# Start-up of the kernel: which queue loads the first activation tiles and gains, and which engine makes the first weight half

A Trainium2 kernel in raw Bass, reviewed for correctness before it was run.

## The reference

~~~python
import math
import jax, jax.numpy as jnp
from jax import lax
import numpy as np
D_MODEL = 1024
BATCH = 1
SEQ = 512
DEPTH = 2
CHUNK = 64
N_MIXERS = 2
EPS = 1e-6
MLA_HEADS = 8
QK_NOPE = 128
QK_ROPE = 64
V_HEAD = 128
Q_LORA = 384
KV_LORA = 256
ROPE_THETA = 10000.0
Q_BLOCK = 128
SSM_WIDTH = D_MODEL
SSM_GROUP = 16
SSM_GROUPS = SSM_WIDTH // SSM_GROUP
SSM_STATE = 64
DT_MIN = 1e-3
DT_MAX = 1e-1
D_FF = 2816
CONV_W = 3
N_MLA_LAYERS = (DEPTH + 1) // 2
N_SSM_LAYERS = DEPTH // 2
kernel_name = "hybrid_mla_s5_convffn_stream_encoder"
def rmsnorm(x, g):
    xf = x.astype(jnp.float32)
    y = xf * lax.rsqrt(jnp.mean(xf * xf, axis=-1, keepdims=True) + EPS)
    return (y * g.astype(jnp.float32)).astype(x.dtype)
def rope_tables(positions):
    inv = 1.0 / (ROPE_THETA ** (jnp.arange(0, QK_ROPE, 2, dtype=jnp.float32) / QK_ROPE))
    ang = positions.astype(jnp.float32)[..., None] * inv
    return jnp.cos(ang), jnp.sin(ang)
def apply_rope(x, cos, sin):
    xf = x.astype(jnp.float32)
    x1, x2 = jnp.split(xf, 2, axis=-1)
    return jnp.concatenate([x1 * cos - x2 * sin, x1 * sin + x2 * cos], axis=-1).astype(x.dtype)
def mla_mixer(h, cos, sin, w_a, g_q, g_kv, w_uq, w_ukv, w_o):
    B, S, _ = h.shape
    H = MLA_HEADS
    a = h @ w_a
    c_q, c_kv, k_rope = jnp.split(a, [Q_LORA, Q_LORA + KV_LORA], axis=-1)
    q = (rmsnorm(c_q, g_q) @ w_uq).reshape(B, S, H, QK_NOPE + QK_ROPE)
    q_nope = q[..., :QK_NOPE]
    q_rope = apply_rope(q[..., QK_NOPE:], cos[:, :, None, :], sin[:, :, None, :])
    k_rope = apply_rope(k_rope, cos, sin)
    kv = (rmsnorm(c_kv, g_kv) @ w_ukv).reshape(B, S, H, QK_NOPE + V_HEAD)
    k_nope = kv[..., :QK_NOPE]
    v = kv[..., QK_NOPE:]
    scale = (QK_NOPE + QK_ROPE) ** -0.5
    nb = S // Q_BLOCK
    key_chunk = jnp.arange(S) // CHUNK
    def block(args):
        qn, qr, i = args
        s = (jnp.einsum('bqhd,bkhd->bhqk', qn, k_nope)
             + jnp.einsum('bqhr,bkr->bhqk', qr, k_rope)).astype(jnp.float32) * scale
        q_chunk = (i * Q_BLOCK + jnp.arange(Q_BLOCK)) // CHUNK
        mask = key_chunk[None, :] <= q_chunk[:, None]
        s = jnp.where(mask[None, None], s, -jnp.inf)
        p = jax.nn.softmax(s, axis=-1).astype(v.dtype)
        return jnp.einsum('bhqk,bkhd->bqhd', p, v)
    qn_b = q_nope.reshape(B, nb, Q_BLOCK, H, QK_NOPE).transpose(1, 0, 2, 3, 4)
    qr_b = q_rope.reshape(B, nb, Q_BLOCK, H, QK_ROPE).transpose(1, 0, 2, 3, 4)
    o = lax.map(block, (qn_b, qr_b, jnp.arange(nb)))
    o = o.transpose(1, 0, 2, 3, 4).reshape(B, S, H * V_HEAD)
    return o @ w_o
def s5_mixer(h, w_in, lam_re, lam_im, log_dt, b_re, b_im, c_re, c_im, d_skip, w_glu):
    B, S, _ = h.shape
    G, P, C = SSM_GROUPS, SSM_STATE, SSM_GROUP
    u = (h @ w_in).astype(jnp.float32).reshape(B, S, G, C)
    dt = jnp.exp(log_dt.astype(jnp.float32))[:, None]
    lr = lam_re.astype(jnp.float32)
    li = lam_im.astype(jnp.float32)
    mag = jnp.exp(lr * dt)
    ar = mag * jnp.cos(li * dt)
    ai = mag * jnp.sin(li * dt)
    den = lr * lr + li * li
    nr = ar - 1.0
    coef_r = (nr * lr + ai * li) / den
    coef_i = (ai * lr - nr * li) / den
    br = b_re.astype(jnp.float32)
    bi = b_im.astype(jnp.float32)
    bbar_r = coef_r[..., None] * br - coef_i[..., None] * bi
    bbar_i = coef_r[..., None] * bi + coef_i[..., None] * br
    bu_r = jnp.einsum('bsgc,gpc->bsgp', u, bbar_r)
    bu_i = jnp.einsum('bsgc,gpc->bsgp', u, bbar_i)
    a_r = jnp.broadcast_to(ar, bu_r.shape)
    a_i = jnp.broadcast_to(ai, bu_i.shape)
    def combine(e1, e2):
        a1r, a1i, b1r, b1i = e1
        a2r, a2i, b2r, b2i = e2
        return (a2r * a1r - a2i * a1i,
                a2r * a1i + a2i * a1r,
                a2r * b1r - a2i * b1i + b2r,
                a2r * b1i + a2i * b1r + b2i)
    _, _, xr, xi = lax.associative_scan(combine, (a_r, a_i, bu_r, bu_i), axis=1)
    y = (jnp.einsum('bsgp,gcp->bsgc', xr, c_re.astype(jnp.float32))
         - jnp.einsum('bsgp,gcp->bsgc', xi, c_im.astype(jnp.float32)))
    y = y.reshape(B, S, SSM_WIDTH) + d_skip.astype(jnp.float32) * u.reshape(B, S, SSM_WIDTH)
    y = jax.nn.gelu(y).astype(h.dtype)
    val, gate = jnp.split(y @ w_glu, 2, axis=-1)
    return val * jax.nn.sigmoid(gate)
def conv_ffn(h, w_up, conv_w, conv_b, w_down):
    up = h @ w_up
    up = lax.conv_general_dilated(up, conv_w[:, None, :], window_strides=(1,),
                                  padding=[(CONV_W - 1, 0)],
                                  dimension_numbers=('NWC', 'WIO', 'NWC'),
                                  feature_group_count=2 * D_FF) + conv_b
    val, gate = jnp.split(up, 2, axis=-1)
    return (jax.nn.silu(gate) * val) @ w_down
def setup_inputs(seed: int = 0) -> dict:
    key = jax.random.key(seed)
    ks = iter(jax.random.split(key, 32))
    f32 = jnp.float32
    def nrm(shape, fan_in):
        return jax.random.normal(next(ks), shape, f32) * (fan_in ** -0.5)
    def gain(shape):
        return 1.0 + 0.02 * jax.random.normal(next(ks), shape, f32)
    Lm, Ls = N_MLA_LAYERS, N_SSM_LAYERS
    G, P, C = SSM_GROUPS, SSM_STATE, SSM_GROUP
    x = jax.random.normal(next(ks), (BATCH, SEQ, D_MODEL), f32)
    offset = jax.random.randint(next(ks), (BATCH, 1), 0, 4096, dtype=jnp.int32)
    positions = (offset + jnp.arange(SEQ, dtype=jnp.int32)[None, :]).astype(jnp.int32)
    mla_w_a = nrm((Lm, D_MODEL, Q_LORA + KV_LORA + QK_ROPE), D_MODEL)
    mla_g_q = gain((Lm, Q_LORA))
    mla_g_kv = gain((Lm, KV_LORA))
    mla_w_uq = nrm((Lm, Q_LORA, MLA_HEADS * (QK_NOPE + QK_ROPE)), Q_LORA)
    mla_w_ukv = nrm((Lm, KV_LORA, MLA_HEADS * (QK_NOPE + V_HEAD)), KV_LORA)
    mla_w_o = nrm((Lm, MLA_HEADS * V_HEAD, D_MODEL), MLA_HEADS * V_HEAD)
    ssm_w_in = nrm((Ls, D_MODEL, SSM_WIDTH), D_MODEL)
    ssm_lambda_re = -0.5 + 0.02 * jax.random.normal(next(ks), (Ls, G, P), f32)
    ssm_lambda_im = math.pi * jnp.arange(P, dtype=f32)[None, None, :] + 0.02 * jax.random.normal(next(ks), (Ls, G, P), f32)
    ssm_log_dt = jax.random.uniform(next(ks), (Ls, G), f32, math.log(DT_MIN), math.log(DT_MAX))
    ssm_b_re = nrm((Ls, G, P, C), 2 * C)
    ssm_b_im = nrm((Ls, G, P, C), 2 * C)
    ssm_c_re = nrm((Ls, G, C, P), 2 * P)
    ssm_c_im = nrm((Ls, G, C, P), 2 * P)
    ssm_d = jax.random.normal(next(ks), (Ls, SSM_WIDTH), f32)
    ssm_w_glu = nrm((Ls, SSM_WIDTH, 2 * D_MODEL), SSM_WIDTH)
    ffn_w_up = nrm((DEPTH, D_MODEL, 2 * D_FF), D_MODEL)
    ffn_conv_w = nrm((DEPTH, CONV_W, 2 * D_FF), CONV_W)
    ffn_conv_b = 0.02 * jax.random.normal(next(ks), (DEPTH, 2 * D_FF), f32)
    ffn_w_down = nrm((DEPTH, D_FF, D_MODEL), D_FF)
    g_mix = gain((DEPTH, D_MODEL))
    g_ffn = gain((DEPTH, D_MODEL))
    g_final = gain((D_MODEL,))
    return {"x": x, "positions": positions,
            "mla_w_a": mla_w_a, "mla_g_q": mla_g_q, "mla_g_kv": mla_g_kv,
            "mla_w_uq": mla_w_uq, "mla_w_ukv": mla_w_ukv, "mla_w_o": mla_w_o,
            "ssm_w_in": ssm_w_in, "ssm_lambda_re": ssm_lambda_re, "ssm_lambda_im": ssm_lambda_im,
            "ssm_log_dt": ssm_log_dt, "ssm_b_re": ssm_b_re, "ssm_b_im": ssm_b_im,
            "ssm_c_re": ssm_c_re, "ssm_c_im": ssm_c_im, "ssm_d": ssm_d, "ssm_w_glu": ssm_w_glu,
            "ffn_w_up": ffn_w_up, "ffn_conv_w": ffn_conv_w, "ffn_conv_b": ffn_conv_b,
            "ffn_w_down": ffn_w_down, "g_mix": g_mix, "g_ffn": g_ffn, "g_final": g_final}
def reference(x, positions, mla_w_a, mla_g_q, mla_g_kv, mla_w_uq, mla_w_ukv, mla_w_o,
              ssm_w_in, ssm_lambda_re, ssm_lambda_im, ssm_log_dt, ssm_b_re, ssm_b_im,
              ssm_c_re, ssm_c_im, ssm_d, ssm_w_glu, ffn_w_up, ffn_conv_w, ffn_conv_b,
              ffn_w_down, g_mix, g_ffn, g_final):
    cos, sin = rope_tables(positions)
    h = x
    for i in range(DEPTH):
        hn = rmsnorm(h, g_mix[i])
        j = i // N_MIXERS
        if i % N_MIXERS == 0:
            mix = mla_mixer(hn, cos, sin, mla_w_a[j], mla_g_q[j], mla_g_kv[j],
                            mla_w_uq[j], mla_w_ukv[j], mla_w_o[j])
        else:
            mix = s5_mixer(hn, ssm_w_in[j], ssm_lambda_re[j], ssm_lambda_im[j], ssm_log_dt[j],
                           ssm_b_re[j], ssm_b_im[j], ssm_c_re[j], ssm_c_im[j], ssm_d[j], ssm_w_glu[j])
        h = h + mix
        h = h + conv_ffn(rmsnorm(h, g_ffn[i]), ffn_w_up[i], ffn_conv_w[i], ffn_conv_b[i], ffn_w_down[i])
    return rmsnorm(h, g_final)
_drawn_inputs = setup_inputs
def setup_inputs(seed=0):
    import zlib
    import numpy as np
    out = dict(_drawn_inputs(seed))
    spreads = {}
    factors = {'mla_g_q': 8.0,
     'mla_g_kv': 8.0,
     'ssm_lambda_re': 64.0,
     'ssm_lambda_im': 18.665,
     'ssm_log_dt': 18.87,
     'ssm_b_re': 34.616,
     'ssm_b_im': 34.68,
     'ssm_c_re': 34.352,
     'ssm_c_im': 34.544,
     'ffn_conv_b': 2.787,
     'g_mix': 6.66,
     'g_ffn': 2.762,
     'g_final': 8.128}
    for name, (base, spread) in spreads.items():
        noise = np.random.default_rng([zlib.crc32(name.encode()), seed]).standard_normal(out[name].shape)
        drawn = base * np.exp(spread * noise) if base else spread * noise
        out[name] = __import__('jax').numpy.asarray(drawn.astype(out[name].dtype))
    for name, factor in factors.items():
        out[name] = (out[name] * factor).astype(out[name].dtype)
    return out
~~~

## The kernel before

This version passed the check below.

Parts that the change does not touch are left out, as marked.

~~~python
from contextlib import ExitStack
import numpy as np
import concourse.bass as bass
from concourse import mybir
P = 128
D, S, DEPTH = 1024, 512, 2
KD = D // P
TT = S // P
EPS = 1e-6
CHUNK = 64
HEADS, NOPE, ROPE, VH = 8, 128, 64, 128
Q_LORA, KV_LORA = 384, 256
KQ, KKV = Q_LORA // P, KV_LORA // P
SCALE = float(NOPE + ROPE) ** -0.5
THETA = 10000.0
D_FF = 2816
NF = D_FF // P
THIRDS = [(0, 8), (8, 8), (16, 6)]
G, PS, C = 64, 64, 16
NQ = G // 2
LQ = S // 64
NK = S // LQ
NJ = KD
GJ = 2 * NQ // NJ
QJ = GJ // 2
RW = 2
RH = 3
TWO_PI = 2.0 * np.pi
MAGIC = 12582912.0
# ... lines 30 to 32 left out
PI_IN = 3.1415925
NEG = -2.0 ** 126
ALU = mybir.AluOpType
ACT = mybir.ActivationFunctionType
AX = mybir.AxisListType
F32 = mybir.dt.float32
FR = mybir.dt.float32r
I32 = mybir.dt.int32
PHASES = [("wa", 6, 8), ("ukv", 4, 8), ("uq", 6, 6), ("wo", 8, 8)]
# ... lines 42 to 46 left out
BLOCKS = {n: b for n, b, _ in PHASES}
UNITS = {n: u for n, _, u in PHASES}
FIRST = {}
PHASE_OF = []
# ... lines 51 to 55 left out
NBLOCKS = _b
NWA, NUNIT_BLOCKS = 6, 10
def nth(b):
    return b + 1 if b < NWA else b + 1 - NUNIT_BLOCKS
WA_READ = {0: 1, 1: 2, 5: 3, 2: 4, 3: 5, 4: 6}
QUNITS = [("r", 0), ("n", 0), ("n", 1), ("r", 1), ("n", 2), ("n", 3), ("r", 2), ("n", 4), ("n", 5), ("r", 3), ("n", 6),
          ("n", 7)]
NUNITS = 2 * HEADS + len(QUNITS)
UNIT_BANK = [(0, 1, 5)[_u % 3] for _u in range(18)] + [(4, 0, 1, 5)[_u % 4] for _u in range(4)] + [0, 1, 0, 1, 0, 1]
UNIT_IN = {0: 24, 2: 25, 4: 26, 6: 27}
# ... lines 66 to 69 left out
UNIT_READ = {}
# ... lines 71 to 75 left out
UNIT_END = {FIRST["ukv"]: 7, FIRST["ukv"] + 1: 8, FIRST["ukv"] + 2: 15, FIRST["ukv"] + 3: 16}
# ... lines 77 to 93 left out
BANK = [_bank(b) for b in range(NBLOCKS)]
# ... lines 95 to 106 left out
NORMS = ["x", "kv", "q", "n_wo", "n_dn02", "n_glu", "n_dn12"]
SQ_END = {"x": 8, "kv": 8 + KKV, "q": 13, "n_wo": 21, "n_dn02": 29, "n_glu": 37, "n_dn12": 45}
WIDTH = {"q": Q_LORA, "kv": KV_LORA}
FFN0 = range(FIRST["wo"], FIRST["win"])
MAT_OPS = 12
OPS_AT = {}
MAT_AT = {}
SPILL_AT = {}
# ... lines 115 to 130 left out
SWAP_AT = {FIRST["uq"] + 1: 0, FIRST["uq"] + 4: 1, FIRST["uq"] + 5: 2, FIRST["wo"]: 3, FIRST["wo"] + 1: 4}
PLACE_FREE = {3: 1, 5: 2, 7: 4}
LAGS_AT = {2: 4, 3: 3, 5: 5, 6: 7}
assert _i == MAT_OPS * NJ and len(MAT_AT) == NJ and len(SPILL_AT) == 2 * NJ
TURN_PIECES = [(2, 0, NQ), (4, 0, NQ), (8, 0, NQ), (16, 0, NQ), (32, 0, NQ // 2), (32, NQ // 2, NQ // 2)]
TURN_AT = {_b: _n for _n, _b in enumerate([FIRST[_p] + _c for _p in ("dn00", "dn01") for _c in range(1, 7)])}
assert len(TURN_AT) == 2 * len(TURN_PIECES) and all(any(_o % 3 == 0 for _o in OPS_AT[_b]) for _b in TURN_AT)
def build(nc, d):
    ctx = ExitStack()
    with ctx:
# ... lines 141 to 149 left out
        def sem(name):
            return ctx.enter_context(nc.semaphore(name))
        X = keep("X", [P, KD, S])
        g_at = base[0]
        GH = keep("GH", [P, KD, S], FR)
        GL = keep("GL", [P, KD, S], FR)
        ah_at = base[0]
        AH = keep("AH", [P, KD, S], FR)
        al_at = base[0]
        AL = keep("AL", [P, KD, S], FR)
        RAW = [keep(f"RAW{i}", [P, 8 * P]) for i in range(RW)]
        WH = [keep(f"WH{i}", [P, 8 * P], FR) for i in range(RH)]
        WL = [keep(f"WL{i}", [P, 8 * P], FR) for i in range(RH)]
        stat_at = base[0]
        RSTD = keep("RSTD", [P, S])
        SS = keep("SS", [P, S])
        SQ = [keep(f"SQ{i}", [P, S]) for i in range(2)]
        diag_at = base[0]
        DIAG = keep("DIAG", [P, TT, P])
        IDENT = keep("IDENT", [P, P])
        ONES = keep("ONES", [P, P])
        GAIN = keep("GAIN", [P, 5 * KD + KQ + KKV])
        CONV = keep("CONV", [P, DEPTH * 2 * NF, 4])
        STD = keep("STD", [P, TT])
        RCOL = keep("RCOL", [P, TT])
        RX = keep("RX", [P, TT])
        MSQ = keep("MSQ", [P, TT])
        EPST = keep("EPST", [P, 1])
        INV = keep("INV", [P, 1])
        MX = keep("MX", [P, 32])
        SM = keep("SM", [P, 32])
        RS = keep("RS", [P, 32])
        DCOL = keep("DCOL", [P, KD])
        MASK = keep("MASK", [P, C])
# ... lines 184 to 199 left out
        PR_ = [None] * TT
        PR_[TT - 1], attn_end = place("P3", [P, S], F32, at)
        FIRST_CHUNKS, _ = place("FIRST_CHUNKS", [P, S], F32, attn_end - 2048)
        PT = [None, None]
        PT[1], _ = place("PT1", [P, TT, S], F32, stat_at)
        CT = [None, None]
        for i in range(2):
            CT[i], _ = place(f"CT{i}", [P, S], F32, q_at + 2048 * (6 + i))
        FB, _ = place("FB", [P, S], F32, q_at + 2048 * 5)
        SSKV, _ = place("SSKV", [P, S], F32, q_at + 2048 * 4)
        RAWR = [place(f"RAWR{i}", [P, S], F32, ah_at + 2048 * (5 + i))[0] for i in range(3)]
        TMP, COS, SIN = (place(n, [P, S], F32, al_at + 2048 * (5 + i))[0] for i, n in enumerate(("TMP", "COS", "SIN")))
        SWAPPED = (TMP, SQ[0])
# ... lines 213 to 216 left out
        TRIG = [None, None]
        TRIG[0], at = place("COSQ", [P, P], F32, at)
        TRIG[1], at = place("SINQ", [P, P], F32, at)
        WARM, _ = place("WARM", [P, S], F32, at)
# ... lines 221 to 224 left out
        Z, CV = [None, None], [None, None]
# ... lines 226 to 230 left out
        OO = [None, None]
# ... lines 232 to 242 left out
        BBI, at = place("BBI", [P, NQ, C], F32, at)
        BBK, at = place("BBK", [P, 2, QJ, 2 * C], F32, at)
        gm_at = at
        PT[0], _ = place("PT0", [P, TT, S], F32, gm_at)
        for i in range(TT - 1):
            PR_[i], _ = place(f"P{i}", [P, (i + 1) * P], F32, gm_at + 2048 * (i + 1))
        GM, at = place("GM", [P, 2, QJ, C, LQ], F32, at)
        BRE, _ = place("BRE", [P, NQ, C], F32, gm_at)
        BIM, _ = place("BIM", [P, NQ, C], F32, gm_at + 2048)
        KP, at = place("KP", [P, C, 2 * LQ - 1], F32, at)
        KT, at = place("KT", [P, LQ, C * LQ], F32, at)
        QX = [place(f"QX{i}", [P, S], FR, a)[0] for i, a in enumerate((bbr_at, bbr_at + 2048, at, diag_at))]
        U2, XR, XI, UB, Y2, YB, RT = ([None, None] for _ in range(7))
        U2 = [None] * 3
        TM, O2 = [None] * NJ, [None] * NJ
        at = f0
        for i in range(2):
            TM[i], at = place(f"TM{i}", [P, 2 * QJ, C * LQ], F32, at)
            O2[i], at = place(f"O2{i}", [P, 2, QJ, C * LQ], F32, at)
        for j, i in ((3, 0), (5, 1), (7, 0)):
            TM[j], O2[j] = TM[i], O2[i]
        for j in (2, 4, 6):
            TM[j], _ = place(f"TM{j}", [P, 2 * QJ, C * LQ], F32, ah_at + 2048 * j)
            O2[j], _ = place(f"O2{j}", [P, 2, QJ, C * LQ], F32, al_at + 2048 * j)
        for i in range(3):
            U2[i], at = place(f"U2{i}", [P, 2 * QJ, NK], F32, at)
        for i in range(2):
            XR[i], at = place(f"XR{i}", [P, QJ, NK + 1], F32, at)
            XI[i], at = place(f"XI{i}", [P, QJ, NK + 1], F32, at)
            UB[i], at = place(f"UB{i}", [P, LQ, NK], F32, at)
            Y2[i], at = place(f"Y2{i}", [P, 2 * QJ, NK], F32, at)
            YB[i], at = place(f"YB{i}", [P, LQ, NK], F32, at)
            RT[i], at = place(f"RT{i}", [P, QJ, NK], F32, at)
        SA, at = place("SA", [P, 2, QJ * NK], F32, at)
        SB, at = place("SB", [P, 2, QJ * NK], F32, at)
        SE, at = place("SE", [P, 2, QJ * NK], F32, at)
        VAL, _ = place("VAL", [P, S], F32, A0)
        SIG, _ = place("SIG", [P, S], F32, A0 + 2048)
        bank = [ctx.enter_context(nc.psum_tensor(f"bank{i}", [P, S], F32)) for i in range(8)]
        OD = nc.dram_tensor("od_scratch", (NJ, P, 2, QJ * C * LQ), F32, kind="Internal").ap()
        KD_ = nc.dram_tensor("kd_scratch", (NJ, P, LQ, C * LQ), F32, kind="Internal").ap()
        UD = nc.dram_tensor("ud_scratch", (NJ, P, LQ, NK), F32, kind="Internal").ap()
        TD = nc.dram_tensor("td_scratch", (3, P, P), F32, kind="Internal").ap()
        YD = nc.dram_tensor("yd_scratch", (NJ, P, LQ, NK), F32, kind="Internal").ap()
        s_raw = [sem(f"raw{i}_loaded") for i in range(RW)]
        s_hi, s_lo, s_mm, s_ev = sem("w_hi"), sem("w_lo"), sem("block_done"), sem("bank_read")
        s_rawh, s_hih, s_loh = [sem("raw0_half"), sem("raw1_half")], sem("w_hi_half"), sem("w_lo_half")
        s_thi, s_act = sem("tile_hi"), sem("tile_lo")
        s_sq, s_ss = sem("squared"), sem("sq_summed")
        s_st, s_std, s_dg, s_bc, s_rstd = sem("stat"), sem("std"), sem("diag"), sem("bcast"), sem("rstd")
        s_x = [sem(f"x{k}_loaded") for k in range(KD)]
        s_par, s_tab, s_pos, s_const = sem("gain_loaded"), sem("tables_loaded"), sem("pos_loaded"), sem("const_made")
        s_sml, s_ang, s_trig = sem("lambda_loaded"), sem("angles"), sem("trig")
        s_ra, s_cs, s_tdw, s_tdr = sem("rotary_angles"), sem("rotary_trig"), sem("trig_written"), sem("trig_spread")
        s_tv, s_fb, s_un, s_uh = sem("latent_squares"), sem("factor_copied"), sem("unit_done"), sem("unit_hi")
        s_read = {"kq": sem("kq_read"), "v": sem("v_read"), "r": sem("rope_read")}
        s_rq, s_rh, s_qr = sem("rope_turned"), sem("rope_hi"), sem("rope_halves")
        s_fc, s_mk, s_qx = sem("first_chunks_loaded"), sem("mask_rows"), [sem(f"QX{i}_copied") for i in range(4)]
        s_den, s_b, s_bb, s_neg = sem("ssm_den"), sem("B_loaded"), sem("B_made"), sem("C_negated")
        s_swp = [sem("even_halves_swapped"), sem("odd_halves_swapped")]
        s_sc, s_mx, s_p, s_pn, s_pt, s_ptc, s_pv = (sem(n) for n in (
            "scores", "row_max", "exps", "probs", "probs_t", "probs_t_copied", "pv"))
        s_c, s_cv, s_sg, s_h = (sem(n) for n in ("tap2", "conv", "gate", "hidden"))
        s_spar, s_pw, s_wk, s_wcs = sem("s5_loaded"), sem("powers"), sem("turn_powers"), sem("turns")
        s_O, s_G, s_bbk, s_et, s_etc = sem("O"), sem("G"), sem("BBK"), sem("ET"), sem("ET_copied")
        s_kp, s_k0, s_kt, s_kw, s_ow = sem("KP"), sem("K0"), sem("KT"), sem("kd_written"), sem("od_written")
        s_tmr, s_or = [sem(f"TM{j}_loaded") for j in range(NJ)], [sem(f"O{j}_loaded") for j in range(NJ)]
        s_uw, s_ur = sem("ud_written"), [sem(f"U{i}_loaded") for i in range(3)]
        s_rt, s_E, s_X, s_Y, s_g = sem("RT"), sem("E"), sem("states"), sem("Y"), sem("gelu")
        s_yw, s_yr = [sem("even_yd_written"), sem("odd_yd_written")], [sem("YB0_loaded"), sem("YB1_loaded")]
        s_sig = sem("sigmoid")
        s_fin, s_out = sem("final"), sem("out_written")
        s_lh, s_xh, s_sqh, s_ssh, s_mh, s_sdh, s_rch, s_bch, s_xg = (sem(n) for n in (
            "last_block_half", "last_x_half", "last_square_half", "sums_half", "stat_half", "final_std_half", "factor_half",
            "factor_spread_half", "x_weighted"))
        HALF = (slice(0, S // 2), slice(S // 2, S))
        SPARE = {FIRST["glu"] + 3: KD - 2, FIRST["glu"] + 4: KD - 4}
        def w_hi(b):
            if b in SPARE:
                return GH[:, SPARE[b]:SPARE[b] + 2, :].rearrange("p a s -> p (a s)")
            return WH[b % RH][:]
        def w_lo(b):
            if b in SPARE:
                return GL[:, SPARE[b]:SPARE[b] + 2, :].rearrange("p a s -> p (a s)")
            return WL[b % RH][:]
        COLUMN_TILES = (slice(0, 64), slice(64, 128))
        PARTS = ((0, 3), (3, 5), (5, 7), (7, 8))
        LAST3 = range(KD - 3, KD)
        LAST = {(j, h): (BANK[NBLOCKS - KD + j] if h == 0 else 6 if j == KD - 3 else BANK[NBLOCKS - KD + j - 1])
                for j in LAST3 for h in range(2)}
        HALF_W = (slice(0, 4 * P), slice(4 * P, 8 * P))
        block = ctx.enter_context(nc.Block())
        def gain(kind, k):
            g0 = {"mix0": 0, "mix1": KD, "ffn0": 2 * KD, "ffn1": 3 * KD, "final": 4 * KD,
                  "q": 5 * KD, "kv": 5 * KD + KQ}[kind]
            return GAIN[:, g0 + k:g0 + k + 1]
        def span(name):
            return range(FIRST[name], FIRST[name] + BLOCKS[name])
        def cmaj(dram):
            return bass.AP(dram.tensor, dram.offset, [[NK, P], [C * LQ * NK, GJ], [1, NK]])
        @block.sync
        def _(sp):
            def load(b):
                if b >= NBLOCKS:
                    return
                name = PHASE_OF[b]
                if b >= RW:
                    sp.wait_ge(s_lo, b - RW + 1)
                n = UNITS[name] * P
                sp.dma_start(RAW[b % RW][:, :n], d["w_" + name][b - FIRST[name]]).then_inc(s_raw[b % RW], 16)
            def load_half(b, h):
                sp.dma_start(RAW[b][:, HALF_W[h]], d["w_wa"][b][:, HALF_W[h]]).then_inc((s_rawh if h == 0 else s_raw)[b], 16)
            def x_in(k):
                sp.dma_start(X[:, k, :], d["x"][k]).then_inc(s_x[k], 16)
            load_half(0, 0)
            x_in(0)
            sp.dma_start(GAIN[:], d["gain"]).then_inc(s_par, 16)
            x_in(1)
            load_half(1, 0)
            x_in(2)
            x_in(3)
            load_half(0, 1)
            load_half(1, 1)
            for k in range(4, KD):
                x_in(k)
            load(2)
            for n in ("lr", "li", "ld"):
                sp.dma_start(small[n][:], d[n]).then_inc(s_sml, 16)
            load(3)
            for t, n in ((IDENT, "ident"), (CONV, "conv"), (DCOL, "dcol")):
                sp.dma_start(t[:], d[n]).then_inc(s_tab, 16)
            for c in range(TT):
                sp.dma_start(POSI[32 * c:32 * c + 32, :], d["pos"][P * c:P * c + P].partition_broadcast(32)).then_inc(s_pos, 16)
            sp.dma_start(INV[:], d["inv"]).then_inc(s_pos, 16)
            for t, n in ((CRE, "cre"), (CIN, "cim"), (MASK, "mask")):
                sp.dma_start(t[:], d[n]).then_inc(s_spar, 16)
            sp.dma_start(FIRST_CHUNKS[:], d["first_chunks"]).then_inc(s_fc, 16)
            def spill(j):
                sp.wait_ge(s_O, j + 1)
                sp.dma_start(OD[j], OO[j % 2][:].rearrange("p r q c s -> p r (q c s)")).then_inc(s_ow, 16)
            def lags(j):
                sp.wait_ge(s_kt, j + 1)
                sp.dma_start(KD_[j], KT[:]).then_inc(s_kw, 16)
            def tables():
                for n, t in enumerate((TRIG[0], TRIG[1], NSIN)):
                    sp.wait_ge(s_cs, n + 1)
                    sp.dma_start(TD[n], t[:]).then_inc(s_tdw, 16)
                sp.wait_ge(s_tdw, 16 * 3)
                for t in (COS, SIN):
                    for a in range(0, P, 32):
                        n = 0 if t is COS else 2 if a % 64 == 0 else 1
                        sp.dma_start(t[a:a + 32, :].rearrange("f (c p) -> f c p", c=TT),
                                     TD[n].rearrange("(c f) p -> f c p", c=TT)).then_inc(s_tdr, 16)
            def swap(k):
                if k == 0:
                    sp.wait_ge(s_ev, WA_READ[5])
                else:
                    sp.wait_ge(s_read["r"], k)
                if k == 1:
                    sp.wait_ge(s_ss, KD + 5)
                if k >= 2:
                    sp.wait_ge(s_rq, k - 1)
                for r0 in range(0, P, 32):
                    r1 = r0 + 32 if r0 % 64 == 0 else r0 - 32
# ... lines 407 to 414 left out
            ROPE_COPY_AT = {FIRST["wo"]: (1,), FIRST["wo"] + 1: (2, 3, 4, 5), FIRST["wo"] + 2: (6, 7)}
# ... lines 416 to 475 left out
                                 ).then_inc(s_out, 16)
            sp.wait_ge(s_out, 16 * 2 * len(PARTS))
        @block.scalar
        def _(act):
            act_ = nc.scalar.activation
            def hi(b):
                if b >= NBLOCKS:
                    return
                n = UNITS[PHASE_OF[b]] * P
                act.wait_ge(s_raw[b % RW], 16 * (b // RW + 1))
                if b in SPARE:
                    act.wait_ge(s_mm, nth(FIRST["win"] + NJ - 1))
                elif b >= RH and PHASE_OF[b - RH] in ("ukv", "uq"):
                    act.wait_ge(s_un, UNIT_END[b - RH])
                elif b >= RH:
                    act.wait_ge(s_mm, nth(b - RH))
                act_(w_hi(b)[:, :n], RAW[b % RW][:, :n], ACT.Copy).then_inc(s_hi, 1)
            def std(norm):
                act.wait_ge(s_st, NORMS.index(norm) + 1)
                if norm in ("kv", "q"):
                    act.wait_ge(s_tv, NORMS.index(norm))
                act_(STD[:], MSQ[:] if norm in ("kv", "q") else bank[2][:, 0:TT], ACT.Sqrt, bias=EPST[:, 0:1],
                     scale=1.0 / WIDTH.get(norm, D)).then_inc(s_std, 1)
            def square(src, dst, key, j):
                act_(dst[:], src, ACT.Square).then_inc(s_sq, 1)
            sm = small
            def x_hi(k):
                act.wait_ge(s_x[k], 16)
                act_(GH[:, k, :], X[:, k, :], ACT.Identity, scale=gain("mix0", k)).then_inc(s_thi, 1)
            def x_square(k):
                if k >= 2:
                    act.wait_ge(s_ss, k - 1)
                square(X[:, k, :], SQ[k % 2], "x", k)
            def latent_square(b, j, used):
                act.wait_ge(s_mm, nth(b))
                act.wait_ge(s_ss, used)
                square(bank[BANK[b]][:], SQ[j], "c", b)
            def latent_hi(b, j):
                act.wait_ge(s_ev, WA_READ[b])
                act_(AH[:, b, :], CT[j][:], ACT.Copy).then_inc(s_thi, 1)
            def factor(norm, dst):
                act.wait_ge(s_bc, NORMS.index(norm) + 1)
                act_(dst[:], bank[3][:], ACT.Copy).then_inc(s_fb, 1)
            def hi_half(b, h):
                act.wait_ge((s_rawh if h == 0 else s_raw)[b], 16)
                act_(WH[b][:, HALF_W[h]], RAW[b][:, HALF_W[h]], ACT.Copy).then_inc(s_hih if h == 0 else s_hi, 1)
            hi_half(0, 0)
            act.wait_ge(s_par, 16)
            for k in range(KD):
                x_hi(k)
                if k == 1:
                    hi_half(1, 0)
                if k == 3:
                    hi_half(0, 1)
                    hi_half(1, 1)
            for k in range(2):
                x_square(k)
            hi(2)
            for k in range(2, 6):
                x_square(k)
            hi(3)
            for k in range(6, KD):
                x_square(k)
            act.wait_ge(s_sml, 16 * 3)
            act_(sm["dt"][:], sm["ld"][:], ACT.Exp).then_inc(s_trig, 1)
            latent_square(0, 0, KD)
            latent_square(1, 1, KD)
            act.wait_ge(s_ang, 1)
            act_(sm["mag"][:], sm["ldt"][:], ACT.Exp).then_inc(s_trig, 1)
            act.wait_ge(s_const, 1)
            std("x")
            hi(4)
            hi(5)
            latent_square(2, 0, KD + KKV)
            factor("x", RSTD)
            std("kv")
            hi(6)
            latent_square(3, 1, KD + KKV)
            factor("kv", FB)
            latent_hi(0, 0)
            latent_hi(1, 1)
            hi(7)
            latent_square(4, 0, KD + KKV + 1)
            std("q")
            hi(8)
            for n in range(2):
                act.wait_ge(s_ra, n + 1)
                act_(TRIG[n][:], TRIG[n][:], ACT.Sin).then_inc(s_cs, 1)
            act.wait_ge(s_cs, 2)
            act_(NSIN[:], TRIG[1][:], ACT.Copy, scale=-1.0).then_inc(s_cs, 1)
            for n, t in enumerate((sm["cs"], sm["sn"])):
                act.wait_ge(s_ang, n + 2)
                act_(t[:], t[:], ACT.Sin).then_inc(s_trig, 1)
# ... lines 569 to 627 left out
            def exps(n):
                qb = n % 4
                N = (qb + 1) * P
# ... lines 631 to 646 left out
            def hi_part(b, h):
                act.wait_ge(s_raw[b % RW], 16 * (b // RW + 1))
                act.wait_ge(s_un, UNIT_END[b - RH])
                m = act_(WH[b % RH][:, HALF_W[h]], RAW[b % RW][:, HALF_W[h]], ACT.Copy)
                if h == 1:
                    m.then_inc(s_hi, 1)
            for n in range(4 * HEADS + 4):
                if n >= 4:
# ... lines 655 to 677 left out
            def next_tile(key, kind, j, b):
                act.wait_ge(s_ev, nth(b))
                if kind != "final":
                    act_(GH[:, j, :], X[:, j, :], ACT.Identity, scale=gain(kind, j)).then_inc(s_thi, 1)
                square(X[:, j, :], SQ[j % 2], key, j)
                if kind == "final":
                    act_(X[:, j, :], X[:, j, :], ACT.Identity, scale=gain(kind, j)).then_inc(s_xg, 1)
            for j, b in enumerate(span("wo")):
                act.wait_ge(s_mm, nth(b))
# ... lines 687 to 765 left out
            def final_squares(h):
                for i, j in enumerate(LAST3):
# ... lines 768 to 773 left out
                    if j < KD - 1:
                        act_(X[:, j, HALF[h]], X[:, j, HALF[h]], ACT.Identity, scale=gain("final", j)).then_inc(s_xg, 1)
            def final_std(h):
                act.wait_ge(s_mh, h + 1)
# ... lines 778 to 839 left out
        def _(dve):
            v = nc.vector
            def lo(b):
                if b >= NBLOCKS:
                    return
                n = UNITS[PHASE_OF[b]] * P
                dve.wait_ge(s_hi, b + 1)
                v.tensor_tensor(w_lo(b)[:, :n], RAW[b % RW][:, :n], w_hi(b)[:, :n].bitcast(F32),
                                ALU.subtract).then_inc(s_lo, 1)
            def add_square(key, j, ss=None, first=False):
# ... lines 850 to 853 left out
                    v.tensor_copy(ss[:], SQ[j % 2][:]).then_inc(s_ss, 1)
                else:
                    dve.wait_ge(s_ss, n)
                    v.tensor_tensor(ss[:], ss[:], SQ[j % 2][:], ALU.add).then_inc(s_ss, 1)
            def rstd_cols(norm, col):
                dve.wait_ge(s_std, NORMS.index(norm) + 1)
                v.reciprocal(col[:], STD[:])
                v.drain()
                if norm in ("kv", "q"):
                    v.scalar_tensor_tensor(out=col[:], in0=col[:], scalar=SCALE if norm == "q" else 1.0, in1=RX[:],
                                           op0=ALU.mult, op1=ALU.mult)
                    v.drain()
                for t in range(TT):
                    m = v.tensor_scalar(DIAG[:, t, :], IDENT[:], col[:, t:t + 1], None, ALU.mult)
                m.then_inc(s_dg, 1)
            def rstd_copy(norm, dst):
                dve.wait_ge(s_bc, NORMS.index(norm) + 1)
                v.tensor_copy(dst[:], bank[3][:]).then_inc(s_rstd, 1)
                v.drain()
            def rstd(norm, dst, col):
                dve.wait_ge(s_std, NORMS.index(norm) + 1)
                v.reciprocal(col[:], STD[:]).then_inc(s_dg, 1)
                rstd_copy(norm, dst)
            v.memset(ONES[:], 1.0)
            v.memset(EPST[:], EPS)
            v.memset(WARM[:], 0.0).then_inc(s_const, 1)
            v.memset(KR2[0][64:128, :].bitcast(F32), 0.0)
            def rotary_angles(dst, cosine):
                v.tensor_scalar(KANG[:], POSF[:], 1.0 / TWO_PI, 0.25 if cosine else 0.0, ALU.mult, ALU.add)
                v.drain()
                v.tensor_scalar(KANG[:], KANG[:], MAGIC, MAGIC, ALU.add, ALU.subtract)
                v.drain()
                src = POSF
                for part in (PI_1, PI_2, PI_3):
                    v.scalar_tensor_tensor(out=dst[:], in0=KANG[:], scalar=-part, in1=src[:], op0=ALU.mult, op1=ALU.add)
                    v.drain()
                    src = dst
                if cosine:
                    v.tensor_scalar(dst[:], dst[:], np.pi / 2, None, ALU.add)
                    v.drain()
                v.tensor_scalar(dst[:], dst[:], PI_IN, -PI_IN, ALU.min, ALU.max).then_inc(s_ra, 1)
            def x_lo(k):
                dve.wait_ge(s_thi, k + 1)
                v.scalar_tensor_tensor(out=GL[:, k, :], in0=X[:, k, :], scalar=gain("mix0", k),
                                       in1=GH[:, k, :].bitcast(F32), op0=ALU.mult, op1=ALU.subtract).then_inc(s_act, 1)
            def lo_half(b, h):
                dve.wait_ge(s_hih if h == 0 else s_hi, b + 1)
                v.tensor_tensor(WL[b][:, HALF_W[h]], RAW[b][:, HALF_W[h]], WH[b][:, HALF_W[h]].bitcast(F32),
                                ALU.subtract).then_inc(s_loh if h == 0 else s_lo, 1)
            lo_half(0, 0)
            dve.wait_ge(s_par, 16)
            for k in range(KD):
                x_lo(k)
                if k == 1:
                    lo_half(1, 0)
                if k == 3:
                    lo_half(0, 1)
                    lo_half(1, 1)
            for k in range(2):
                add_square("x", k, first=(k == 0))
            lo(2)
            for k in range(2, 6):
                add_square("x", k)
            lo(3)
            for k in range(6, KD):
                add_square("x", k)
            def latent(b, j, factor):
                g = gain("kv", b) if b < KKV else gain("q", b - KKV)
                dve.wait_ge(s_fb, factor)
                if b >= KKV:
                    dve.wait_ge(s_act, TILE0["c"] + b - 1)
                v.scalar_tensor_tensor(out=CT[j][:], in0=bank[BANK[b]][:], scalar=g, in1=FB[:],
                                       op0=ALU.mult, op1=ALU.mult).then_inc(s_ev, 1)
            def latent_lo(b, j):
                dve.wait_ge(s_thi, TILE0["c"] + b + 1)
                v.tensor_tensor(AL[:, b, :], CT[j][:], AH[:, b, :].bitcast(F32), ALU.subtract).then_inc(s_act, 1)
            def mean_square(norm):
                c0 = TT * NORMS.index(norm)
                dve.wait_ge(s_st, NORMS.index(norm) + 1)
                v.tensor_tensor(MSQ[:], bank[2][:, c0:c0 + TT], RX[:], ALU.mult)
                v.drain()
                v.tensor_tensor(MSQ[:], MSQ[:], RX[:], ALU.mult).then_inc(s_tv, 1)
            dve.wait_ge(s_sq, KD + KKV)
            v.tensor_tensor(SSKV[:], SQ[0][:], SQ[1][:], ALU.add).then_inc(s_ss, 2)
            dve.wait_ge(s_tab, 16 * 3)
            rstd_cols("x", RX)
            lo(4)
            dve.wait_ge(s_pos, 16 * 5)
            v.tensor_copy(POSF[:], POSI[:])
            v.drain()
            v.tensor_scalar(POSF[:], POSF[:], INV[:, 0:1], None, ALU.mult)
            v.drain()
            lo(5)
            mean_square("kv")
            add_square("c", KKV, first=True)
            rstd_cols("kv", RCOL)
# ... lines 950 to 996 left out
            def lo_part(b, h):
                dve.wait_ge(s_hi, b + 1)
                m = v.tensor_tensor(WL[b % RH][:, HALF_W[h]], RAW[b % RW][:, HALF_W[h]],
                                    WH[b % RH][:, HALF_W[h]].bitcast(F32), ALU.subtract)
                if h == 1:
                    m.then_inc(s_lo, 1)
# ... lines 1003 to 1035 left out
            def row_max(n):
                qb = n % 4
                N = (qb + 1) * P
# ... lines 1039 to 1043 left out
            def normalize(n):
                qb = n % 4
                N = (qb + 1) * P
# ... lines 1047 to 1089 left out
            def next_tile(key, kind, j, first=False):
                if kind != "final":
                    dve.wait_ge(s_thi, TILE0[key] + j + 1)
                    v.scalar_tensor_tensor(out=GL[:, j, :], in0=X[:, j, :], scalar=gain(kind, j),
                                           in1=GH[:, j, :].bitcast(F32), op0=ALU.mult,
                                           op1=ALU.subtract).then_inc(s_act, 1)
# ... lines 1096 to 1263 left out
            def final_scale(h, parts):
                dve.wait_ge(s_bch, h + 1)
                dve.wait_ge(s_xg, KD - 3 + 2 * h + 2)
                for k, e in parts:
                    factor = bank[3 + 2 * h][:, HALF[h]]
                    if e == KD:
                        v.scalar_tensor_tensor(out=X[:, k, HALF[h]], in0=X[:, k, HALF[h]], scalar=gain("final", k),
                                               in1=factor, op0=ALU.mult, op1=ALU.mult).then_inc(s_fin, 1)
                    else:
# ... lines 1273 to 1505 left out
        def _(pe):
# ... lines 1507 to 1527 left out
                return mm(out[:, t * P:(t + 1) * P], RCOL[:, t:t + 1].broadcast_to([P, P]), IDENT[:], start=True, stop=True)
            def bcast(norm):
                pe.wait_ge(s_dg, NORMS.index(norm) + 1)
                if norm.startswith("n_"):
                    for t in range(TT):
                        m = spread_column(bank[3], t)
                    m.then_inc(s_bc, 1)
                    return
                mm(bank[3][:], ONES[:], DIAG[:].rearrange("p a b -> p (a b)"), start=True, stop=True).then_inc(s_bc, 1)
            def first_pair(name, tile0, n, hi_, lo_, norm=None, ahead=0):
                B = FIRST[name]
                ready(B)
                if name == "wo":
                    pe.wait_ge(s_act, tile0 + HEADS - 1)
                for k in range(n - 1):
                    if name != "wo":
                        pe.wait_ge(s_act, tile0 + k + 1)
                    unit(B, k, hi_, lo_, k, k == 0, False)
                def second(k):
                    if k == 0:
                        ready(B + 1)
                    return unit(B + 1, k, hi_, lo_, k, k == 0, k == n - 1)
                for k in range(ahead):
                    second(k)
                pe.wait_ge(s_act, tile0 + n)
                unit(B, n - 1, hi_, lo_, n - 1, False, True).then_inc(s_mm, 1)
                if norm:
                    stats(norm)
                for k in range(ahead, n):
                    m = second(k)
                    if name == "win" and k == ahead:
                        bcast(norm)
                m.then_inc(s_mm, 1)
                if norm:
                    ready(B + 2)
                    for k in range(n):
                        if name != "win" and k == 2:
                            bcast(norm)
                        m = unit(B + 2, k, hi_, lo_, k, k == 0, k == n - 1)
                    m.then_inc(s_mm, 1)
            def whole(b, n, hi_, lo_):
                ready(b)
                for k in range(n):
                    m = unit(b, k, hi_, lo_, k, k == 0, k == n - 1)
                m.then_inc(s_mm, 1)
            pe.wait_ge(s_const, 1)
            for _ in range(4):
                mm(bank[3][:], ONES[:], WARM[:], start=True, stop=True)
            def some(b, ks):
                if 0 in ks and b < 2:
                    pe.wait_ge(s_loh, b + 1)
                elif 0 in ks or (4 in ks and b < 2):
                    ready(b)
                for k in ks:
                    if b == 0:
                        pe.wait_ge(s_act, TILE0["x"] + k + 1)
                    m = unit(b, k, GH, GL, k, k == 0, k == KD - 1)
                if KD - 1 in ks:
                    m.then_inc(s_mm, 1)
            some(0, range(0, 2))
            some(1, range(0, 2))
            for k in range(2, KD):
                some(0, (k,))
                some(1, (k,))
            some(2, range(0, 8))
            some(3, (0,))
            stats("x")
            some(3, (1, 2, 3, 4))
            pe.wait_ge(s_std, 1)
            stats("kv", SSKV)
            some(3, (5, 6, 7))
            bcast("x")
            some(4, range(0, 6))
            pe.wait_ge(s_fb, 1)
            bcast("kv")
            some(4, (6, 7))
            some(5, range(0, 8))
            pe.wait_ge(s_tv, 1)
            stats("q")
            def unit_free(u):
                before = [w for w in range(u) if UNIT_BANK[w] == UNIT_BANK[u]]
                if before:
                    kind, n = UNIT_READ[before[-1]]
                    pe.wait_ge(s_read[kind], n)
                elif UNIT_BANK[u] == 4:
                    pe.wait_ge(s_ev, WA_READ[4])
                else:
                    pe.wait_ge(s_ev, WA_READ[{0: 0, 1: 1, 5: 5}[UNIT_BANK[u]]])
            def project(u):
                kind, i = unit_kind(u)
                out = bank[UNIT_BANK[u]][:]
                unit_free(u)
                if kind == "k":
# ... lines 1621 to 1626 left out
                elif kind == "v":
# ... lines 1628 to 1630 left out
                    for k in range(KKV):
                        wh, wl = (w[b % RH][:, 512 * k:512 * k + 512] for w in (WH, WL))
                        mm(out, AH[:, k, ts], wh, start=(k == 0), stop=False)
                        mm(out, AH[:, k, ts], wl, start=False, stop=False)
# ... lines 1635 to 1655 left out
            def scores(n):
                h, qb = n // 4, n % 4
                N = (qb + 1) * P
# ... lines 1659 to 1713 left out
            WO = FIRST["wo"]
# ... lines 1715 to 1775 left out
            def last_half(j, h, ks):
# ... lines 1777 to 1779 left out
                for k in ks:
                    wh, wl = (w[b % RH][:, k * P:(k + 1) * P] for w in (WH, WL))
                    out = bank[LAST[j, h]][:, HALF[h]]
                    mm(out, wh, AH[:, k, HALF[h]], start=(k == 0), stop=False)
# ... lines 1784 to 1898 left out
def kernel(**inp):
# ... lines 1900 to 1913 left out
    put("inv", np.tile((1.0 / (np.float32(THETA) ** (np.arange(0, ROPE, 2, dtype=np.float32) / np.float32(ROPE)))
                        ).astype(np.float32), 4)[:, None])
    cols = lambda g: g.reshape(-1, P).T
    put("gain", np.concatenate([cols(a["g_mix"][0]), cols(a["g_mix"][1]), cols(a["g_ffn"][0]), cols(a["g_ffn"][1]),
                                cols(a["g_final"]), cols(a["mla_g_q"][0]), cols(a["mla_g_kv"][0])], axis=1))
    put("ident", np.eye(P, dtype=np.float32))
# ... lines 1920 to 1953 left out
    put("mask", np.tile(np.eye(C, dtype=np.float32), (P // C, 1)))
    nc = bacc.Bacc("TRN2", target_bir_lowering=False, num_devices=1, dynamic_dma_scratch_size=1024)
    d = {}
    for name, x in arrays.items():
        d[name] = nc.dram_tensor("in_" + name, x.shape, mybir.dt.from_np(x.dtype), kind="ExternalInput").ap()
    d["out"] = nc.dram_tensor("out", (KD, P, S), F32, kind="ExternalOutput").ap()
# ... lines 1960 to 1963 left out
~~~

## The change

The change shortens the time to the first real matmul. The loads of `X[:, 0, :]`, `GAIN` and `X[:, 1, :]` move from the sync queue to the scalar queue, so that both sequencers issue start-up loads in parallel. The high part of the first half of weight block 0 is made by the vector engine with a `tensor_copy`, announced on a new semaphore `s_h0`, which leaves the scalar engine free to begin with the `x` tiles. One of the four warm-up matmuls is dropped to fit the earlier start.

~~~diff
--- before.py
+++ after.py
@@ -285,8 +285,9 @@
         TD = nc.dram_tensor("td_scratch", (3, P, P), F32, kind="Internal").ap()
         YD = nc.dram_tensor("yd_scratch", (NJ, P, LQ, NK), F32, kind="Internal").ap()
         s_raw = [sem(f"raw{i}_loaded") for i in range(RW)]
         s_hi, s_lo, s_mm, s_ev = sem("w_hi"), sem("w_lo"), sem("block_done"), sem("bank_read")
+        s_h0 = sem("first_w_hi_half")
         s_rawh, s_hih, s_loh = [sem("raw0_half"), sem("raw1_half")], sem("w_hi_half"), sem("w_lo_half")
         s_thi, s_act = sem("tile_hi"), sem("tile_lo")
         s_sq, s_ss = sem("squared"), sem("sq_summed")
         s_st, s_std, s_dg, s_bc, s_rstd = sem("stat"), sem("std"), sem("diag"), sem("bcast"), sem("rstd")
@@ -354,11 +355,8 @@
                 sp.dma_start(RAW[b][:, HALF_W[h]], d["w_wa"][b][:, HALF_W[h]]).then_inc((s_rawh if h == 0 else s_raw)[b], 16)
             def x_in(k):
                 sp.dma_start(X[:, k, :], d["x"][k]).then_inc(s_x[k], 16)
             load_half(0, 0)
-            x_in(0)
-            sp.dma_start(GAIN[:], d["gain"]).then_inc(s_par, 16)
-            x_in(1)
             load_half(1, 0)
             x_in(2)
             x_in(3)
             load_half(0, 1)
@@ -518,9 +516,11 @@
                 act_(dst[:], bank[3][:], ACT.Copy).then_inc(s_fb, 1)
             def hi_half(b, h):
                 act.wait_ge((s_rawh if h == 0 else s_raw)[b], 16)
                 act_(WH[b][:, HALF_W[h]], RAW[b][:, HALF_W[h]], ACT.Copy).then_inc(s_hih if h == 0 else s_hi, 1)
-            hi_half(0, 0)
+            nc.scalar.dma_start(X[:, 0, :], d["x"][0]).then_inc(s_x[0], 16)
+            nc.scalar.dma_start(GAIN[:], d["gain"]).then_inc(s_par, 16)
+            nc.scalar.dma_start(X[:, 1, :], d["x"][1]).then_inc(s_x[1], 16)
             act.wait_ge(s_par, 16)
             for k in range(KD):
                 x_hi(k)
                 if k == 1:
@@ -896,11 +896,13 @@
                 dve.wait_ge(s_thi, k + 1)
                 v.scalar_tensor_tensor(out=GL[:, k, :], in0=X[:, k, :], scalar=gain("mix0", k),
                                        in1=GH[:, k, :].bitcast(F32), op0=ALU.mult, op1=ALU.subtract).then_inc(s_act, 1)
             def lo_half(b, h):
-                dve.wait_ge(s_hih if h == 0 else s_hi, b + 1)
+                dve.wait_ge(s_hi if h == 1 else s_h0 if b == 0 else s_hih, b + 1 if h == 1 else 1)
                 v.tensor_tensor(WL[b][:, HALF_W[h]], RAW[b][:, HALF_W[h]], WH[b][:, HALF_W[h]].bitcast(F32),
                                 ALU.subtract).then_inc(s_loh if h == 0 else s_lo, 1)
+            dve.wait_ge(s_rawh[0], 16)
+            v.tensor_copy(WH[0][:, HALF_W[0]], RAW[0][:, HALF_W[0]]).then_inc(s_h0, 1)
             lo_half(0, 0)
             dve.wait_ge(s_par, 16)
             for k in range(KD):
                 x_lo(k)
@@ -1570,9 +1572,9 @@
                 for k in range(n):
                     m = unit(b, k, hi_, lo_, k, k == 0, k == n - 1)
                 m.then_inc(s_mm, 1)
             pe.wait_ge(s_const, 1)
-            for _ in range(4):
+            for _ in range(3):
                 mm(bank[3][:], ONES[:], WARM[:], start=True, stop=True)
             def some(b, ks):
                 if 0 in ks and b < 2:
                     pe.wait_ge(s_loh, b + 1)
~~~

## The check

The check is the build for the chip, then a run in the instruction-level simulator with its race detector on. The run must end, and the outputs must be finite and agree with the reference within bounds. The ways it can end:

A. it passes
B. a data race: two accesses to the same memory (SBUF, PSUM or DRAM) that nothing orders, a PSUM bank conflict among them
C. a semaphore race: a wait that different increments can meet, or an increment or clear that is not ordered with a wait and can change what the wait sees
D. deadlock or hang: instructions wait on each other for ever, whether the build finds the cycle, the simulator stops, or the run times out
E. NaN or inf turns up in an output or on the way
F. wrong values: finite, but they differ from the reference by more than the check allows
G. a read of memory that was never written or still holds another tile's data, or an access out of bounds
H. the build refuses the kernel: no space, an operand or instruction that the hardware rules do not allow, or a check of the builder such as low-precision accumulation
I. the chip stops the program with an error

## The review, before the run

**First weight half, `WH[0][:, HALF_W[0]]`.** The scalar write `hi_half(0, 0)` is gone. The vector engine now writes it after `dve.wait_ge(s_rawh[0], 16)`, and `load_half(0, 0)` is the only increment of that semaphore. The next vector instruction reads the same bytes. The DRAIN does not make a same-engine read-after-write safe (the Trainium skill, "VectorE: DVE Perf Modes"), so a wait or an explicit drain is needed. It is there: the copy does `.then_inc(s_h0, 1)` and `lo_half(0, 0)` waits for `s_h0` at 1.

**The rewritten wait.** `s_hi if h == 1 else s_h0 if b == 0 else s_hih, b + 1 if h == 1 else 1` gives four cases.
- (0,0) waits `s_h0` ≥ 1.
- (1,0) waits `s_hih` ≥ 1.
- (0,1) waits `s_hi` ≥ 1.
- (1,1) waits `s_hi` ≥ 2.

`s_hih` used to reach 2. Only `hi_half(1, 0)` increments it now, so its total is 1 and the threshold was lowered to match. A stale 2 here would have hung. No other shown wait names `s_hih`, and the tensor engine uses `s_loh`.

**Tensor engine reads.** `some(0, ...)` waits `s_loh` ≥ 1. That comes from `lo_half(0, 0)`, which has itself waited for the copy, so high and low parts are both ordered. `some(1, ...)` waits `s_loh` ≥ 2, reached only after `s_hih` and hence after the scalar write of `WH[1]`. The second halves keep the `s_hi`, `s_lo` chain.

**Reuse of `RAW[0]`.** `load(2)` waits `s_lo` ≥ 1, which is `lo_half(0, 1)`. That follows the new copy and `lo_half(0, 0)` in vector order, and it waits for the scalar read through `s_hi`. The old `lo_half(0, 0)` read already relied on the same order.

**Reuse of `WH[0]`.** `hi(3)` waits `s_mm` ≥ `nth(0)` = 1. Block 0's matmuls follow `s_loh`, so the new vector write and read are both behind it. `hi_half(0, 1)` writes the other 512 columns, which are disjoint.

**Moved loads.** `s_x[0]`, `s_x[1]` and `s_par` each still get one increment of 16, now from the scalar queue. The scalar engine waits `s_par` and then `s_x[k]` in `x_hi(k)`. The vector engine waits `s_par` before the loop and `s_thi` ≥ k+1 in `x_lo`. No reader relied on the sync queue's order. Plain DMAs from the scalar queue are legal.

**Deadlock.** The scalar engine issues three DMAs with no wait before them. The sync engine issues its loads without a wait up to `load(2)`. The vector engine's first wait needs only the first of those. At k = 1 the scalar engine does `hi_half(1, 0)` after two tiles and the vector engine does `lo_half(1, 0)` after two `x_lo`. No cycle appears.

**Warm-up.** Three matmuls to `bank[3]` instead of four use `start=True, stop=True` and read `ONES` and `WARM` after `s_const`. The result is never used. Later users of the bank and of the `WARM` bytes are ordered by later tensor instructions, as before.

**Semaphore count.** The shown list has 126 names and becomes 127.

**Numerics, the least trusted place.** The split needs `tensor_copy` from F32 to float32r to round as the scalar Copy did. The vector engine already writes float32r outputs for `WL` and `GL`. If its rounding differed slightly, the low part `RAW - WH` would absorb the difference. Only a copy that did not round at all would lose the low part, and then only for four of the eight units in one block.

Shapes match on both sides: `[P, 4 * P]` to `[P, 4 * P]`.

Chances: A 92%, B 2%, C 1%, D 1%, E 0.5%, F 1.5%, G 0.5%, H 1%, I 0.5%.

Forecast: A

## The result

The version passed the check. It also gave the right result on a Trainium2 chip.

## An earlier try

An earlier version of this change failed with a semaphore race:

~~~text
SemaphoreRace: Activation (I-798) increments semaphore 108:w_hi_half from 1 to 2 and is not ordered after DVE (I-2603)'s wait for it >= 1, which can be met by DVE (I-2601) (incremented it to 1) and also by this update: on hardware the wait may pass after either.
~~~

From that version to this one:

~~~diff
--- before.py
+++ after.py
@@ -280,18 +280,19 @@
         SIG, _ = place("SIG", [P, S], F32, A0 + 2048)
         bank = [ctx.enter_context(nc.psum_tensor(f"bank{i}", [P, S], F32)) for i in range(8)]
         OD = nc.dram_tensor("od_scratch", (NJ, P, 2, QJ * C * LQ), F32, kind="Internal").ap()
         KD_ = nc.dram_tensor("kd_scratch", (NJ, P, LQ, C * LQ), F32, kind="Internal").ap()
         UD = nc.dram_tensor("ud_scratch", (NJ, P, LQ, NK), F32, kind="Internal").ap()
         TD = nc.dram_tensor("td_scratch", (3, P, P), F32, kind="Internal").ap()
         YD = nc.dram_tensor("yd_scratch", (NJ, P, LQ, NK), F32, kind="Internal").ap()
         s_raw = [sem(f"raw{i}_loaded") for i in range(RW)]
         s_hi, s_lo, s_mm, s_ev = sem("w_hi"), sem("w_lo"), sem("block_done"), sem("bank_read")
+        s_h0 = sem("first_w_hi_half")
         s_rawh, s_hih, s_loh = [sem("raw0_half"), sem("raw1_half")], sem("w_hi_half"), sem("w_lo_half")
         s_thi, s_act = sem("tile_hi"), sem("tile_lo")
         s_sq, s_ss = sem("squared"), sem("sq_summed")
         s_st, s_std, s_dg, s_bc, s_rstd = sem("stat"), sem("std"), sem("diag"), sem("bcast"), sem("rstd")
         s_x = [sem(f"x{k}_loaded") for k in range(KD)]
         s_par, s_tab, s_pos, s_const = sem("gain_loaded"), sem("tables_loaded"), sem("pos_loaded"), sem("const_made")
         s_sml, s_ang, s_trig = sem("lambda_loaded"), sem("angles"), sem("trig")
         s_ra, s_cs, s_tdw, s_tdr = sem("rotary_angles"), sem("rotary_trig"), sem("trig_written"), sem("trig_spread")
         s_tv, s_fb, s_un, s_uh = sem("latent_squares"), sem("factor_copied"), sem("unit_done"), sem("unit_hi")
@@ -890,23 +891,23 @@
                 if cosine:
                     v.tensor_scalar(dst[:], dst[:], np.pi / 2, None, ALU.add)
                     v.drain()
                 v.tensor_scalar(dst[:], dst[:], PI_IN, -PI_IN, ALU.min, ALU.max).then_inc(s_ra, 1)
             def x_lo(k):
                 dve.wait_ge(s_thi, k + 1)
                 v.scalar_tensor_tensor(out=GL[:, k, :], in0=X[:, k, :], scalar=gain("mix0", k),
                                        in1=GH[:, k, :].bitcast(F32), op0=ALU.mult, op1=ALU.subtract).then_inc(s_act, 1)
             def lo_half(b, h):
-                dve.wait_ge(s_hih if h == 0 else s_hi, b + 1)
+                dve.wait_ge(s_hi if h == 1 else s_h0 if b == 0 else s_hih, b + 1 if h == 1 else 1)
                 v.tensor_tensor(WL[b][:, HALF_W[h]], RAW[b][:, HALF_W[h]], WH[b][:, HALF_W[h]].bitcast(F32),
                                 ALU.subtract).then_inc(s_loh if h == 0 else s_lo, 1)
             dve.wait_ge(s_rawh[0], 16)
-            v.tensor_copy(WH[0][:, HALF_W[0]], RAW[0][:, HALF_W[0]]).then_inc(s_hih, 1)
+            v.tensor_copy(WH[0][:, HALF_W[0]], RAW[0][:, HALF_W[0]]).then_inc(s_h0, 1)
             lo_half(0, 0)
             dve.wait_ge(s_par, 16)
             for k in range(KD):
                 x_lo(k)
                 if k == 1:
                     lo_half(1, 0)
                 if k == 3:
                     lo_half(0, 1)
                     lo_half(1, 1)
~~~

## Which parts matter

Each of these was run through the same check:

- the change without its part at lines 358 to 360 (from `x_in(0)`) of the kernel before: failed with a data race ("RaceCondition: Single-core race (core 0) / WRITE(X_49) without proper synchronization with prior op WRITE(X_49) that updates x0_loaded to 16, but this WRITE only waited on x0_loaded >= 0. Both are SDMA packets (numbered per (queue, engine) ring, over the whole run, in the order their producers registered them): prior is packets on HWDGE queue of Activation (qActDynamicHW) engines 0,1,2,3,4,5,6,7,8,9,10,11,12,13,14,15 (#0 on engine 0); current is packets on HWDGE queue of SP (qSPDynamicHW) engines 0,1,2,3,4,5,6,7,8,9,10,11,12,13,14,15 (#1 on engine 0): di")
- the change without its part at lines 522 to 522 (from `hi_half(0, 0)`) of the kernel before: failed with a data race ("RaceCondition: Single-core race (core 0) / WRITE(WH0_56) without proper synchronization with prior op WRITE(WH0_56) which is DVE instruction #5, but this WRITE is only synchronized with DVE instructions through #0. / Prior Instruction I-2600 : DVE TensorCopy wait:S[raw0_half]>=16 out=[dt.float32r@WH0_56_set:[[1024, 128], [1, 512]]] in=[dt.float32@RAW0_54_set:[[1024, 128], [1, 512]]]  update:S[first_w_hi_half]++1")
- the change without its part at lines 900 to 903 (from `dve.wait_ge(s_hih if h == 0 else s_hi, b + 1)`) of the kernel before: read memory that it had not written, or went out of bounds ("RuntimeError: Attempt to read data for sbuf tensor WH0_56 (id: 13) accessed memory that's uninitialized")

## Why

The risk lies in the hand-over of `WH[0][:, HALF_W[0]]` from the scalar engine to the vector engine, and in the semaphores that announce the weight halves.

**The new hand-over.** In the changed code the vector engine copies the half with `v.tensor_copy(WH[0][:, HALF_W[0]], RAW[0][:, HALF_W[0]]).then_inc(s_h0, 1)`, and `lo_half(0, 0)` waits for `s_h0` at 1. That copy is the only increment of `s_h0`, so the wait has one meaning: the copy is done. The tensor engine reads the half only behind `pe.wait_ge(s_loh, b + 1)`, which `lo_half(0, 0)` feeds.

**Why one shared counter failed.** The earlier try put the copy's increment on `s_hih`, where `hi_half(1, 0)` on the scalar engine also adds 1. The error names the case: the vector wait for `>= 1` "can be met by DVE (I-2601)" or by the Activation update. If the scalar increment came first, the wait could pass with the copy unfinished, and the subtraction could read stale bytes. Before the change both increments of `s_hih` came from the scalar engine in program order, so the value 1 had a single cause. Moving one increment to another engine took that away. The fix gives `s_h0` to the copy and leaves `s_hih` with one increment, so `lo_half(1, 0)` waits for 1. Keeping `b + 1` there would wait for 2 on a semaphore that ends at 1, and would hang (not run).

**The copy itself.** Without the part at lines 900 to 903, the wait goes back to `s_hih` and nothing writes the half before `lo_half(0, 0)` reads it. By the code, `hi_half(1, 0)` alone then brings `s_hih` to 1, which lets `lo_half(0, 0)` through. The run stopped on memory in `WH0_56` that is "uninitialized". This shows that the part is needed and fits the account above, though the message does not name the reader.

**The scalar write had to go.** With the part at line 522 left out, `hi_half(0, 0)` stays and writes the same bytes as the copy. The detector reported two writes of `WH0_56`, the earlier one a DVE TensorCopy, with nothing that orders them. By the diff that variant also lacks all loads of `X` tiles 0 and 1 and of `GAIN`, so it would stall at `act.wait_ge(s_par, 16)` as well. The race was reported first.

**The moved loads.** With lines 358 to 360 kept, the sync and scalar queues both load `X` tile 0. The detector reported two unordered writes to `X_49`, one from each queue. In the passing version each tile has one loader, and `s_x[0]`, `s_x[1]` and `s_par` each get one increment of 16 against a wait for 16. The scalar engine issues these loads with no wait before them and only then waits for `s_par`, so it does not wait for a load that it has not issued.

**Reuse of `RAW[0]`.** `load(2)` waits `s_lo` at 1, which `lo_half(0, 1)` raises after the copy and `lo_half(0, 0)` in vector order. The reuse is ordered by that line.

**What the evidence does not settle.** No run isolates the three warm-up matmuls, and no timing is shown. Whether the vector copy rounds to float32r bit for bit like the scalar Copy is not shown; the outputs stayed within the check's bounds.

## On a chip

The version gave the right result on a Trainium2 chip, so nothing is open about that run. In general a simulator pass leaves open whether the chip's vector engine rounds the float32r copy as the simulator does; nothing shown compares the two bit for bit. One chip run also leaves open every timing it did not happen to take, for which the order argued from the code and the race detector's pass stand.

## The review in hindsight

The review was right. Two steps decided it: it took the rewritten wait apart into four cases with their thresholds, and it observed "Only `hi_half(1, 0)` increments it now, so its total is 1 and the threshold was lowered to match". That settles the hang on `s_hih`, and it also shows that the second cause for the value 1, which made the earlier try fail, is gone.

A real gap remains. The review explained why a wait or an explicit drain is needed between the copy and the subtraction, but not why a new semaphore is needed in place of `s_hih`. It never stated the rule that different increments must not be able to meet one wait, and that two engines raising `s_hih` would let the wait for 1 pass on block 1's half. The code showed this: `hi_half(1, 0)` on the scalar engine raises `s_hih` with no order against the vector engine's copy. Saying so would have closed the semaphore race explicitly, where the review gave it 1% without a line of its own.

The reading of the moved loads and of the removed `hi_half(0, 0)` agrees with the runs that left those parts out.

## What to carry to other kernels

When one producer of a counted semaphore moves to another engine, list every increment of that semaphore and ask which engine makes each one. If different increments can meet one wait, give the moved producer its own semaphore and recount the thresholds left on the old one. When a load or a write moves to another engine, check that the old copy is deleted: two queues or engines writing the same bytes raced in both runs where an old one stayed.
